# A change to a kernel

A Trainium2 kernel in Tile. Each change is traced through the code before it is run; then its result is given, and at the end why.

## The inputs

From the reference program:

~~~python
D_MODEL = 2048
BATCH = 1
SEQ = 256
DEPTH = 1
HEAD_DIM = 128
ATTN_Q_HEADS = 16
ATTN_KV_HEADS = 4
ATTN_GROUP = ATTN_Q_HEADS // ATTN_KV_HEADS
IDX_HEADS = 16
IDX_DIM = 64
TOPK_MAX = 256
Q_BLOCK = 128
RET_HEADS = 8
RET_QK_DIM = 128
RET_V_DIM = 256
RET_CHUNK = 128
ROPE_BASE = 10000.0
D_FF = 4 * D_MODEL
EPS = 1e-6
ATTN_W = ATTN_Q_HEADS * HEAD_DIM
KV_W = ATTN_KV_HEADS * HEAD_DIM
IDX_Q_W = IDX_HEADS * IDX_DIM
RET_QK_W = RET_HEADS * RET_QK_DIM
RET_V_W = RET_HEADS * RET_V_DIM
IN_SPLITS = (ATTN_W, KV_W, KV_W, IDX_Q_W, IDX_DIM, IDX_HEADS,
             RET_QK_W, RET_QK_W, RET_V_W, RET_V_W, D_MODEL, D_MODEL)
D_IN = ATTN_W + 2 * KV_W + IDX_Q_W + IDX_DIM + IDX_HEADS + 2 * RET_QK_W + 2 * RET_V_W + 2 * D_MODEL
kernel_name = "hybrid_dsa_retention_gated_block"
_drawn_inputs = setup_inputs
def setup_inputs(seed: int = 0) -> dict:
    key = jax.random.key(seed)
    ks = jax.random.split(key, 14)
    def w(k, shape, fan_in):
        return jax.random.normal(k, shape, jnp.float32) * fan_in ** -0.5
    def gain(k, shape):
        return 1.0 + 0.02 * jax.random.normal(k, shape, jnp.float32)
    return {
        "x": jax.random.normal(ks[0], (BATCH, SEQ, D_MODEL), jnp.float32),
        "ln1_g": gain(ks[1], (DEPTH, D_MODEL)),
        "w_in": w(ks[2], (DEPTH, D_MODEL, D_IN), D_MODEL),
        "q_norm_g": gain(ks[3], (DEPTH, HEAD_DIM)),
        "k_norm_g": gain(ks[4], (DEPTH, HEAD_DIM)),
        "ret_gn_g": gain(ks[5], (DEPTH, RET_V_W)),
        "ret_gn_b": 0.02 * jax.random.normal(ks[6], (DEPTH, RET_V_W), jnp.float32),
        "w_up_attn": w(ks[7], (DEPTH, ATTN_W, D_MODEL), ATTN_W),
        "w_up_ret": w(ks[8], (DEPTH, RET_V_W, D_MODEL), RET_V_W),
        "w_out": w(ks[9], (DEPTH, D_MODEL, D_MODEL), D_MODEL),
        "ln2_g": gain(ks[10], (DEPTH, D_MODEL)),
        "w_ff1": w(ks[11], (DEPTH, D_MODEL, D_FF), D_MODEL),
        "w_ff2": w(ks[12], (DEPTH, D_FF, D_MODEL), D_FF),
    }
def setup_inputs(seed=0):
    import zlib
    import numpy as np
    out = dict(_drawn_inputs(seed))
    spreads = {}
    factors = {'ln1_g': 2.672,
     'q_norm_g': 8.0,
     'k_norm_g': 8.0,
     'ret_gn_g': 8.0,
     'ret_gn_b': 8.0,
     'ln2_g': 9.87}
    for name, (base, spread) in spreads.items():
        noise = np.random.default_rng([zlib.crc32(name.encode()), seed]).standard_normal(out[name].shape)
        drawn = base * np.exp(spread * noise) if base else spread * noise
        out[name] = __import__('jax').numpy.asarray(drawn.astype(out[name].dtype))
    for name, factor in factors.items():
        out[name] = (out[name] * factor).astype(out[name].dtype)
    return out
~~~

## The kernel

This version passes the check below. Parts that the changes do not touch are left out, as marked.

~~~python
import math
from contextlib import ExitStack, nullcontext
import numpy as np
import concourse.bass as bass
import concourse.tile as tile
from concourse import mybir
from concourse._compat import with_exitstack
F32 = mybir.dt.float32
F32R = mybir.dt.float32r
I32 = mybir.dt.int32
U16 = mybir.dt.uint16
AF = mybir.ActivationFunctionType
ALU = mybir.AluOpType
AX = mybir.AxisListType
P = 128
D = 2048
S = 256
T = S // P
DK = D // P
BN = 512
HD = 128
NKV = 4
GRP = 4
IH = 16
ID = 64
RH = 8
RD = 128
RV = 256
DFF = 4 * D
KC, HC = 4, 2
FG = 8
NG = DFF // (FG * P)
TOPK = min(256, S // 4)
EPS = 1e-6
BIG = 1e30
GONE = -3e38
OFF_AQ, OFF_AK, OFF_AV, OFF_IQ = 0, 2048, 2560, 3072
OFF_RQ, OFF_RK, OFF_RV, OFF_RG, OFF_GA, OFF_GB = 4176, 5200, 6224, 8272, 10320, 12368
IN = 368
IW = 3 * IN
C_ID = 0
C_CM = 128
C_DEC = 256
C_END = 2304
# ... lines 45 to 65 left out
    return c, tab.reshape(P, -1)
def stream():
    b = []
    def cols(key, off, n):
        b.extend(((key, i), "w_in", 0, DK, off + i * BN, BN) for i in range(n))
    cols("AK", OFF_AK, 1)
    b += [(("I", i), "w_in", 0, DK, OFF_IQ + i * IN, IN) for i in range(3)]
    cols("AV", OFF_AV, 1)
    cols("AQ", OFF_AQ, 4)
    cols("RQ", OFF_RQ, 2)
    cols("RK", OFF_RK, 2)
    for key, off in (("GA", OFF_GA), ("GB", OFF_GB)):
        for u in range(2):
            for q, (k0, i) in QUARTERS.items():
                b += [((q, (key, u), h), "w_in", k0 + h * KC, KC, off + (2 * u + i) * BN, BN) for h in range(HK // KC)]
    b += [(("UA", i), "w_up_attn", 0, DK, i * BN, BN) for i in range(4)]
    cols("RG", OFF_RG, 4)
    cols("RV", OFF_RV, 4)
    b += [(("UR", i), "w_up_ret", 0, DK, i * BN, BN) for i in range(4)]
    b += [(("O", i), "w_out", 0, DK, i * BN, BN) for i in range(4)]
    b += [(("F1", i), "w_ff1", 0, DK, i * BN, BN) for i in (1, 0)]
    for g in range(1, NG):
        for q, (k0, i) in QUARTERS.items():
            b += [((q, g, h), "w_ff1", k0 + h * KC, KC, g * FG * P + i * BN, BN) for h in range(HK // KC)]
    for g in range(NG):
        for i in range(D // BN):
            b += [(("F2", g, i, h), "w_ff2", g * FG + h * KC, KC, i * BN, BN) for h in F2_HALVES]
    return b
HK = DK // 2
QUARTERS = {"A": (0, 0), "B": (0, 1), "C": (HK, 1), "D": (HK, 0)}
X11, X12, X22, G5, G6, G3, G7, X21 = 0, 1, 2, 3, 4, 5, 6, 6
PRODUCTS = ((X11, "A"), (G5, "A"), (G7, "B"), (G3, "C"), (G6, "C"), (X12, "D"), (X22, "D"))
ORDER = (0, 1, 3, 2, 4, 5, 6)
SUMS = {3: ("A", "B", 0), 6: ("A", "B", 1), 9: ("B", "C", 0), 12: ("B", "C", 1),
        15: ("C", "A", 0), 18: ("C", "A", 1), 22: ("D", "C", 0), 25: ("D", "C", 1)}
TIED = {(("GA", 0), ("A", "B", 1)): 4, (("GA", 0), ("B", "C", 0)): 8, (("GA", 1), ("B", "C", 0)): 2, (("GA", 1), ("B", "C", 1)): 4,
        (1, ("A", "B", 1)): 4, (1, ("B", "C", 0)): 4, (1, ("C", "A", 0)): 4}
F2_HALVES = (1, 0)
F2_COLS = [(i, h) for h in F2_HALVES for i in range(2)] + [(i, h) for i in range(2, D // BN) for h in F2_HALVES]
def merged(g):
    f = iter([("F2", g - 1, i, h, s) for i, h in F2_COLS for s in range(KC // HC)])
    out = []
    for n, p in enumerate(ORDER):
        for h in range(HK // KC):
            out += [("Q", g, n, h, s) for s in range(KC // HC)]
            out.append(next(f))
        if p == 4:
            out.append(next(f))
    return out + list(f)
PAIR = (("UR", 0), ("UR", 1))
OPAIR = (("O", 0), ("O", 1))
OTILES = {"A": (OPAIR[0], 0), "B": (OPAIR[1], 0), "C": (OPAIR[1], 1), "D": (OPAIR[0], 1)}
OSUMS = {2: ("A", "B"), 5: ("B", "C"), 8: ("C", "A"), 12: ("D", "C")}
OMIX = [("S", 0, 0), ("S", 0, 1), (OPAIR[0], 2, 0), (OPAIR[0], 2, 1), ("S", 1, 0), ("S", 1, 1), ("S", 2, 0), ("S", 2, 1),
        ("S", 3, 0), ("S", 3, 1), (OPAIR[0], 3, 0), ("S", 4, 0), ("S", 4, 1), (OPAIR[0], 3, 1), ("S", 5, 0), ("S", 5, 1),
        (OPAIR[1], 2, 0), (OPAIR[1], 2, 1), ("S", 6, 0), ("S", 6, 1), (OPAIR[1], 3, 0), (OPAIR[1], 3, 1)]
PARTS = ((0, 1), (2,), (3,))
F1_PARTS = ((1, (0, 1, 2)), (0, (0,)), (1, (3,)), (0, (1, 2, 3)))
BESIDE = {"GA": "UA", "GB": "RG"}
def beside(key, u):
    f = iter([((BESIDE[key], 2 * u + i), h, s) for i in (1, 0) for h in range(DK // KC) for s in range(KC // HC)])
    begin = (key, u) == ("GA", 0)
    out = [next(f) for _ in range(4 if begin else 0)]
    for n, p in enumerate(ORDER):
        for h in range(HK // KC):
            out += [("Q", (key, u), n, h, s) for s in range(KC // HC)]
            if not begin or 2 * n + h not in (0, 10, 13):
                out.append(next(f))
        if p == 4:
            out.append(next(f))
    return out + list(f)
@with_exitstack
def block_kernel(ctx, tc, cst, rot, xt, gains, w, x, ret_gn_g, ret_gn_b, out):
    nc = tc.nc
    x, out = x[0], out[0]
    cp = ctx.enter_context(tc.tile_pool(name="cp", bufs=1))
    wp = ctx.enter_context(tc.tile_pool(name="wp", bufs=1))
    rp = ctx.enter_context(tc.tile_pool(name="rp", bufs=1, side="right"))
    sp = ctx.enter_context(tc.tile_pool(name="sp", bufs=1, side="right"))
    px = ctx.enter_context(tc.tile_pool(name="px", bufs=1, side="right"))
    ap = [ctx.enter_context(tc.tile_pool(name="a0", bufs=1)), tc.alloc_tile_pool(name="a1", bufs=1, reuse_waits="tile")]
    ep = tc.alloc_tile_pool(name="ep", bufs=1, side="right", reuse_waits="tile")
    dp = ctx.enter_context(tc.tile_pool(name="dp", bufs=1, space=bass.MemoryType.DRAM))
    PS = {}
    def banks(**n):
        for pool in reversed(list(PS.values())):
            pool.release()
        PS.clear()
        for name, bufs in n.items():
            PS[name] = tc.alloc_tile_pool(name=name + str(len(uid)), bufs=bufs, space=bass.MemoryType.PSUM, reuse_waits="tile")
        uid.append(0)
    uid = [0]
    ONE = dict(pm=4, pt=2, pa=2)
    TWO = dict(pf=4, pq=3, pt=1)
    THREE = dict(pq=4, pf=4)
    banks(**ONE)
    W_NORM, W_SOFT, W_GN, W_CROSS, W_ROWS, W_LAST, W_QUERY, W_PROBS, W_INDEX = 3, 5, 7, 8, 7, 6, 5, 5, 5
    n_stg, n_mid, n_sm = 8, {"ep": 12, "e4": 20, "e5": 14}, 24
    late = {"ep": ep, "stg": ep}
    n_stage = [0]
    def nm(s):
        uid[0] += 1
        return f"{s}_{uid[0]}"
    def stage(shape=(P, BN)):
        n_stage[0] += 1
        pool, bufs = (late["stg"], 2 if late["stg"] is not late.get("f2") else 4) if n_stage[0] % 4 == 0 and "stg" in late else (sp, n_stg - 2)
        return pool.tile(list(shape), F32, tag="stg", name=nm("stg"), bufs=bufs)
    def mid(shape, dtype=F32):
        return late["ep"].tile(list(shape), dtype, tag="mid", name=nm("mid"), bufs=n_mid[late["ep"].name])
    def small(w):
        return sp.tile([P, w], F32, tag="small", name=nm("small"), bufs=n_sm)
    def psum_t():
        return PS["pt"].tile([P, BN], F32, tag="pt", name=nm("pt"))
    def psum_a():
        return PS["pa"].tile([P, BN], F32, tag="pa", name=nm("pa"))
    def act_pair(slot):
        a = ap[slot].tile([P, DK, 2, S], F32R, tag="act", name=nm("act"))
        return a[:, :, 0, :], a[:, :, 1, :], a
    work = []
    def step():
        for g in list(work):
            if next(g, work) is work:
                work.remove(g)
    def drain():
        while work:
            step()
    gT = cp.tile([P, 2 * DK + 2], F32, name="gT")
    nc.scalar.dma_start(gT, gains)
    g1, g2 = gT[:, 0:DK], gT[:, DK:2 * DK]
    gq, gk = gT[:, 2 * DK:2 * DK + 1], gT[:, 2 * DK + 1:2 * DK + 2]
    xts = px.tile([P, DK, S], F32, tag="big2", name="xts")
    nc.scalar.dma_start(xts[:, :1, :], xt[:, :1, :])
    xsb = [stage() for _ in range(T * 4)]
    csb = cp.tile([P, C_DEC], F32, name="csb")
    ident = csb[:, C_ID:C_ID + P]
    cmk = csb[:, C_CM:C_CM + P]
    warm = cp.tile([P, P], F32, name="warm")
    nc.vector.memset(warm, 0.0)
    wps = psum_a()
    for _ in range(11):
        nc.tensor.matmul(wps[:, :P], warm, warm, start=True, stop=True)
    wout = small(8)
    nc.scalar.activation(wout, warm[:, :8], AF.Copy)
    nc.vector.memset(warm, 1.0)
    at, B, use, off = {}, {}, [], 0
    for key, name, _, nk, _, n in stream():
        B[key] = (nk, n)
        for h in range(nk // KC):
            at[key, h] = (w[off:off + KC * P * n].rearrange("(p c n) -> p c n", p=P, c=KC), n)
            if name != "w_ff2" and key[0] not in QUARTERS and key[0] not in BESIDE.values() and key not in PAIR + OPAIR and key[0] != "F1":
                use += [(z, h, s) for s in range(KC // HC) for z in {("AK", 0): (), ("I", 0): (("AK", 0), key)}.get(key, (key,))]
            off += KC * P * n
        if key == ("RG", 3):
            use += [z for gate in BESIDE for u in range(2) for z in beside(gate, u)]
        if key == PAIR[-1]:
            use += [(z, h, s) for part in PARTS for z in PAIR for h in part for s in range(KC // HC)]
        if key == OPAIR[-1]:
            use += OMIX
        if key == ("F1", 0):
            use += [(("F1", i), h, s) for i, part in F1_PARTS for h in part for s in range(KC // HC)]
    for g in range(1, NG):
        use += merged(g)
    use += [("F2", NG - 1, i, h, s) for i, h in F2_COLS for s in range(KC // HC)]
    def tile_of(item):
        if item[0] == "Q":
            return (PRODUCTS[ORDER[item[2]]][1], item[1], item[3]), 0
        if item[0] == "F2":
            return item[:4], 0
        if item[0] == "S":
            return OTILES[PRODUCTS[ORDER[item[1]]][1]]
        return item[0], item[1]
    def sum_of(item):
        if item[0] == "Q":
            one = SUMS.get(4 * item[2] + 2 * item[3] + item[4])
            if one:
                return [((x, item[1], one[2]), 0) for x in one[:2]]
        if item[0] == "S":
            return [OTILES[x] for x in OSUMS.get(2 * item[1] + item[2], ())]
        return []
    loads, first_use, last_use = [], [], {}
    for i, item in enumerate(use):
        for key in [tile_of(item)] + sum_of(item):
            last_use[key] = i
            if key not in loads[-64:]:
                loads.append(key)
                first_use.append(i)
    one, two = loads.index((("B", ("GA", 0), 1), 0)), loads.index((("UA", 1), 2))
    loads.insert(two, loads.pop(one))
    first_use.insert(two, min(first_use.pop(one), first_use[two]))
    assert one > two and len(loads) == len(set(loads)) == len(at)
    raws, parts, lows = {}, {}, []
    next_load, next_split, now, second_w, n_second = [0], [0], [0], [0], [0]
    quarter, fourth, slots = {}, set(), [-1] * 4
    def ring(key):
        return key[0][0] in BESIDE.values() or (key[0][0] == "F2" and key[0][1] < NG - 1)
    LOAD_AHEAD, SPLIT_AHEAD = 8, 2
    HT = KC // HC
    XROWS = (3, 5, 6, 7)
    def load(i):
        key = loads[i]
        src, n = at[key]
        if ring(key):
            r = raws[key] = late["rawc"][:, second_w[0] % 2]
            second_w[0] += 1
        else:
            j = min(range(4), key=lambda z: slots[z])
            pool, tag, bufs = rp, f"raw{j}", 1
            if key[0][0] in QUARTERS:
                phase = type(key[0][1])
                quarter[phase] = quarter.get(phase, 0) + 1
# ... lines 276 to 279 left out
            r = raws[key] = pool.tile([P, KC, BN], F32, tag=tag, name=nm("raw"), bufs=bufs)
        if i >= 2 * DK // KC:
            nc.sync.dma_start(r[:, :, :n], src)
        elif i % 2:
# ... lines 284 to 295 left out
    def split(i):
        item = use[i]
        key, h = tile_of(item), item[-1]
# ... lines 299 to 304 left out
        pool, bufs = wp, 3
        if i % 4 == 3 and "f1" in late and (late["f1_to"] is None or i < late["f1_to"]):
            pool, bufs = late["f1"], 1
            fourth.add(i)
        hi = pool.tile([P, HC, BN], F32R, tag="whi", name=nm("whi"), bufs=bufs)
        lo = pool.tile([P, HC, BN], F32R, tag="wlo", name=nm("wlo"), bufs=bufs)
# ... lines 311 to 316 left out
    def room(i):
        if ring(loads[i]):
            return second_w[0] - n_second[0] // HT < 2
        return loads[i][0][0] in QUARTERS or min(slots) < next_split[0]
    def depth(i):
        j = i + (3 - i) % 4
        return SPLIT_AHEAD + (j in fourth or (j == i + 3 and "f1" in late and (late["f1_to"] is None or j < late["f1_to"])))
    def ahead(i):
        while True:
            while next_load[0] < len(loads) and first_use[next_load[0]] <= i + LOAD_AHEAD and room(next_load[0]):
                load(next_load[0])
                next_load[0] += 1
            if next_split[0] >= min(len(use), i + depth(i) + 1):
                break
            n_second[0] += ring(tile_of(use[next_split[0]]))
            split(next_split[0])
            next_split[0] += 1
    def weights(what):
        i = now[0]
        assert use[i] == what, (use[i], what)
        now[0] += 1
        ahead(i)
        return parts.pop(i)
    def run_block(key, act, before=None, ps=None, k0=0, k1=None):
        nk, n = B[key]
        ps = ps or [PS["pm"].tile([P, BN], F32, tag="pm", name=nm("pm")) for _ in range(T)]
        for k in range(k0, k1 or nk):
            if k % HC == 0:
                ws = weights((key, k // KC, k % KC // HC))
            if before:
                before(k)
            step()
            products(ps, [p[:, :n] for p in (ws[0][:, k % HC], ws[1][:, k % HC])], [act(k, t) for t in range(T)], k == 0, k == nk - 1)
        return [p[:, :n] for p in ps]
    def products(ps, ws, xs, first, last, skip=False):
        hi, lo = ws
        for p, (h, l) in zip(ps, xs):
            d = p[:, :hi.shape[-1]]
            nc.tensor.matmul(d, h, hi, start=first, stop=False, skip_group_check=skip)
            nc.tensor.matmul(d, h, lo, start=False, stop=False, skip_group_check=skip)
            nc.tensor.matmul(d, l, hi, start=False, stop=last, skip_group_check=skip)
    def of(a):
        return lambda k, t: tuple(z[:, k, t * P:(t + 1) * P] for z in a[:2])
    def rsqrt(v, n, mul):
        a, y, u = small(n), small(n), small(n)
        nc.vector.tensor_scalar(a, v, mul, EPS, op0=ALU.mult, op1=ALU.add)
        nc.vector.tensor_scalar(y.bitcast(I32), a.bitcast(I32), -0.5, float(0x5F3759DF), op0=ALU.mult, op1=ALU.add)
        for _ in range(3):
            nc.vector.tensor_tensor(u, y, y, op=ALU.mult)
            nc.vector.scalar_tensor_tensor(u, u, -0.5, a, op0=ALU.mult, op1=ALU.mult)
            nc.vector.scalar_tensor_tensor(y, u, 1.5, y, op0=ALU.add, op1=ALU.mult)
        return y
    def split_into(act, k0, nk, t, ps):
        src = ps.rearrange("p (c i) -> p c i", c=nk)
        hi = act[0][:, k0:k0 + nk, t * P:(t + 1) * P]
        lo = act[1][:, k0:k0 + nk, t * P:(t + 1) * P]
        nc.scalar.activation(hi, src, AF.Copy)
        nc.vector.tensor_tensor(lo, src, hi.bitcast(F32), op=ALU.subtract)
    def split_pair(dst, src):
        nc.scalar.activation(dst[0], src, AF.Copy)
        nc.vector.tensor_tensor(dst[1], src, dst[0].bitcast(F32), op=ALU.subtract)
    def interleaved(a):
        return a.bitcast(U16).rearrange("p (j h) -> p h j", h=2)
    def planes(a):
        return a.bitcast(U16).rearrange("p (h j) -> p h j", h=2)
    def turned(src, halves, wait, tied=False, dst=None, mirror=None):
# ... lines 383 to 387 left out
        for _ in range(wait):
            yield
        with tc.issue_after(late["split"]):
            if dst is None or len(dst.shape) == 2:
                nc.scalar.activation(interleaved(halves if dst is None else dst), planes(mirror), AF.Copy)
            else:
                nc.scalar.activation(dst.bitcast(U16).rearrange("p c (i h) -> p h c i", h=2), planes(mirror).rearrange("p h (c i) -> p h c i", i=P), AF.Copy)
    def turn_in(act, k0, t, src, tile_for, wait, land=W_CROSS, tied=False, mirror=None):
        for _ in range(wait):
            yield
        halves = tile_for((P, BN))
        yield from turned(src, halves, land, tied, mirror=mirror)
        split_into(act, k0, 4, t, halves)
    hT = act_pair(0)
    ss1 = small(T * 4)
    def prepare(k):
        for c in range(k + 2 if k else 0, min(k + 3, DK)):
            g, src = g1[:, c:c + 1], xts[:, c, :]
            nc.scalar.activation(hT[0][:, c, :], src, AF.Copy, scale=g)
            nc.vector.scalar_tensor_tensor(hT[1][:, c, :], src, g, hT[0][:, c, :].bitcast(F32),
                                           op0=ALU.mult, op1=ALU.subtract)
    def squares(k):
        if k == 6:
            nc.sync.dma_start(csb, cst[:, :C_DEC])
        for i in {8: (0, 1), 10: (2, 3), 11: (4, 5), 13: (6, 7)}.get(k, ()):
            nc.scalar.activation(xsb[i], xsb[i], AF.Square, accum_out=ss1[:, i:i + 1])
    psK, psI = ([PS["pm"].tile([P, BN], F32, tag="pm", name=nm("pm")) for _ in range(T)] for _ in range(2))
    for k in range(0, DK, HC):
        run_block(("AK", 0), of(hT), before=lambda c: (prepare(c), squares(c)), ps=psK, k0=k, k1=k + HC)
        psI = run_block(("I", 0), of(hT), ps=psI, k0=k, k1=k + HC)
    ss = small(T)
    nc.vector.tensor_reduce(ss, ss1.rearrange("p (t i) -> p t i", t=T), axis=AX.X, op=ALU.add)
    r1 = cp.tile([P, T], F32, name="r1")
    nc.vector.tensor_copy(r1, rsqrt(ss, T, 1.0 / D))
    rows = [r1[:, t:t + 1] for t in range(T)]
    rho = cp.tile([P, 1], F32, name="rho")
    nc.vector.reciprocal(rho, rows[0])
    nc.vector.tensor_tensor(rho, rho, rows[1], op=ALU.mult)
    def evict(dst, ps, t, func=AF.Copy):
        nc.scalar.activation(dst, ps, func, scale=rows[t])
    def evicted(ps, t):
        a = stage()
        evict(a, ps, t)
        return a
    def query_scales(ps, r):
        hs = small(4 * T)
        for t in range(T):
            sq = stage()
            nc.scalar.activation(sq, ps[t], AF.Square, scale=rows[t])
            nc.vector.tensor_reduce(hs[:, 4 * t:4 * t + 4], sq.rearrange("p (h d) -> p h d", h=4), axis=AX.X, op=ALU.add)
            yield
        y = rsqrt(hs, 4 * T, 1.0 / HD)
        for t in range(T):
            c = slice(4 * t, 4 * t + 4)
            nc.vector.tensor_scalar(r[:, c], y[:, c], rows[t], HD ** -0.5, op0=ALU.mult, op1=ALU.mult)
# ... lines 443 to 455 left out
    kT = ep.tile([P, NKV, S], F32, tag="kT", name="kT")
    vv = px.tile([P, 2, T, NKV * HD], F32R, tag="big2", name="vv")
    gqk = cp.tile([P, 1], F32, name="gqk")
    nc.vector.tensor_tensor(gqk, gq, gk, op=ALU.mult)
    def key_heads(tiles):
        yield from row_heads(tiles)
        for _ in range(W_NORM):
            yield
        for t, a in enumerate(tiles):
            work.append(key_tile(t, a))
    def key_tile(t, a):
        for _ in range(2 * t):
            yield
        halves = ep.tile([P, BN], F32, tag="halves", name=nm("halves"), bufs=2)
        yield from turned(a, halves, W_CROSS + 2)
        nc.scalar.activation(kT[:, :, t * P:(t + 1) * P], halves.rearrange("p (h i) -> p h i", h=4), AF.Copy, scale=gqk)
    work.append(key_heads([evicted(psK[t], t) for t in range(T)]))
    iqs = ep.tile([P, T, IW], F32, tag="big", name="iqs")
    turned_iq = set()
    def index_tile(t, half):
        for _ in range(t if half else 4 + 2 * t):
            yield
        if "iqT" not in late:
            late["ik2"] = mid([P, T, 2, ID])
            late["iqT"] = ep.tile([P, IH // 2, S], F32, tag="a1", name="iqT")
        c = IH // 4
        dst = late["iqT"][:, half * c:(half + 1) * c, t * P:(t + 1) * P]
        yield from turned(iqs[:, t, half * BN:(half + 1) * BN], stage(), W_INDEX + t if half else W_CROSS, dst=dst)
        turned_iq.add((t, half))
    for i in range(3):
        ps = run_block(("I", i), of(hT)) if i else psI
        for t in range(T):
            evict(iqs[:, t, i * IN:(i + 1) * IN], ps[t], t)
# ... lines 489 to 491 left out
    def indexer():
        ik2, iqT = late["ik2"], late["iqT"]
        iw = cp.tile([P, T, IH], F32, name="iw")
# ... lines 495 to 497 left out
        for _ in range(3):
            yield
        ps = psum_t()
# ... lines 501 to 504 left out
        def logits(t, h0):
            n = (t + 1) * P
            per = BN // n
            banks = [z() for z in (psum_a, psum_t) for _ in range(2)]
            for a in range(2 * per):
                for e in range(2):
                    c = a % per * n
                    nc.tensor.matmul(banks[a // per * 2 + e][:, c:c + n],
                                     iqT[e * ID:(e + 1) * ID, h0 // 2 + a, t * P:(t + 1) * P],
                                     ikT[e * ID:(e + 1) * ID, :n], start=True, stop=True)
            rl = [stage() for _ in banks]
            for r, b in zip(rl, banks):
# ... lines 517 to 519 left out
        for t, h0, needs in ((1, 0, {(1, 0)}), (0, 0, {(0, 0), (0, 1)}), (1, IH // 2, {(1, 1)})):
            while not needs <= turned_iq:
                yield
            for _ in range(0 if t else 2):
# ... lines 524 to 546 left out
        for t in range(T):
            n = (t + 1) * P
            m = ep.tile([P, n], F32, tag=f"mb{t}", name=f"mb{t}")
# ... lines 550 to 554 left out
        keys = late["keys"] = ep.tile([P, 2, NKV, S], F32R, tag="a1", name="keys")
# ... lines 556 to 559 left out
    work.append(indexer())
    ps = run_block(("AV", 0), of(hT))
    for t in range(T):
        evict(vv[:, 0, t, :], ps[t], t)
# ... lines 564 to 566 left out
    def query_tile(j, t, ps, r):
        halves = stage()
        yield from turned(ps, halves, W_QUERY + (j == 0) + t, mirror=stage())
        q = halves.rearrange("p (h i) -> p h i", h=GRP)
        if t:
            q = [mid([P, GRP, P], F32R) for _ in range(2)]
            split_pair(q, halves.rearrange("p (h i) -> p h i", h=GRP))
        for _ in range(2 if t or not j else 1):
            yield
        work.append(attend_tile(j, t, q, r))
    def attend_tile(j, t, qT, r):
        while "keys" not in late:
            yield
        keys = late["keys"]
# ... lines 581 to 584 left out
        for h0 in range(0, GRP, per):
            s = mid([P, per, n])
            ps = psum_a()
            for a in range(per):
                d = ps[:, a * n:(a + 1) * n]
                if t:
                    products([d], [keys[:, z, j, :] for z in range(2)], [[z[:, h0 + a, :] for z in qT]], True, True)
                else:
                    nc.tensor.matmul(d, qT[:, h0 + a, :], kT[:, j, :n], start=True, stop=True)
            nc.vector.tensor_tensor(s, ps.rearrange("p (a s) -> p a s", a=per),
                                    mb[t].unsqueeze(1).to_broadcast([P, per, n]), op=ALU.add)
# ... lines 596 to 606 left out
        for _ in range(W_SOFT):
            yield
        pTs = []
        by_dma = not t and j < NKV - 1
        if by_dma:
            halves = ep.tile([P, BN], F32, tag="halves", name=nm("halves"), bufs=2)
# ... lines 613 to 626 left out
        yield
        po = psum_a()
        for c, pT in enumerate(pTs):
            products([po], pT, [tuple(vv[:, a, c, j * HD:(j + 1) * HD] for a in range(2))], c == 0, c == t)
        split_into(oT, GRP * j, GRP, t, po)
    for j in range(NKV):
        ps = run_block(("AQ", j), of(hT))
        r = cp.tile([P, GRP * T], F32, name=nm("r"))
        tiles = [query_tile(j, t, ps[t], r) for t in range(T)]
        for z in tiles:
            next(z)
        work.extend(tiles)
        work.append(query_scales(ps, r))
    rqkd = dp.tile([P, 2, 2, T, BN], F32, name="rqkd")
    mgd, sgbd, sgd = (dp.tile([P, T, D], F32, name=z) for z in ("mgd", "sgbd", "sgd"))
    late["n_rot"] = late["scaled"] = 0
    def rotated(a, t, which, i):
        last = (which, i) == (1, 1)
        for _ in range(2 * t if last else (6, 5, 3)[2 * which + i]):
# ... lines 646 to 660 left out
        for _ in range(W_LAST if last else 2 * t):
            yield
        if not last:
            halves = e2.tile([P, BN], F32, tag="halves", name=nm("halves"), bufs=2)
        yield from turned(b, halves, W_CROSS if which == 0 else 6)
        nc.gpsimd.dma_start(rqkd[:, which, i, t], halves)
    def forms_h():
        diag, ps = stage((P, P)), psum_t()
        nc.vector.tensor_scalar(diag, ident, rho, None, op0=ALU.mult)
        nc.tensor.matmul(ps[:, :P], warm, diag, start=True, stop=True)
        nc.scalar.activation(ratio, ps[:, :P], AF.Copy)
        yield
        X2 = late["X2"] = gp.tile([P, 2, HK, P], F32, tag="g3", name="X2")
        def whole(d, t, half):
            hi, lo = (hT[a][:, half * HK:half * HK + HK, t * P:(t + 1) * P].bitcast(F32) for a in range(2))
            nc.vector.tensor_tensor(d, hi, lo, op=ALU.add)
        def put(g, d, a, b):
            nc.vector.tensor_tensor(d, a, b, op=ALU.subtract)
            nc.scalar.activation(g[0], d, AF.Copy)
            yield
            nc.vector.tensor_tensor(g[1], d, g[0].bitcast(F32), op=ALU.subtract)
            for _ in range(5):
                yield
        for half in range(2):
            whole(X2[:, half], 1, half)
            yield
            for q in range(0, HK, 4):
                z = X2[:, half, q:q + 4]
                nc.vector.tensor_tensor(z, z, ratio.unsqueeze(1).to_broadcast([P, 4, P]), op=ALU.mult)
                yield
        late["X2 made"] = True
        whole(X1, 0, 0)
        for _ in range(2):
# ... lines 694 to 698 left out
        for _ in range(2):
# ... lines 700 to 702 left out
        late["G3"] = gp.tile([P, 2, HK, P], F32R, tag="g3", name="G3")
        yield from put([late["G3"][:, a] for a in range(2)], tmp, tmp, X1)
        late["forms"] = True
    def scaled(b):
        assert late["X2 made"]
        late["scaled"] = b + 1
        z = late["X2"][:, b // 2, b % 2 * 4:b % 2 * 4 + 4]
        hi, lo = (hT[a][:, 4 * b:4 * b + 4, P:] for a in range(2))
        nc.scalar.activation(hi, z, AF.Copy)
        nc.vector.tensor_tensor(lo, z, hi.bitcast(F32), op=ALU.subtract)
    for which, key in ((0, "RQ"), (1, "RK")):
        for i in range(2):
            last = (which, i) == (1, 0)
            ps = run_block((key, i), of(hT), before=(lambda k: scaled(k // 4 - 1) if k in (4, 8, 12) else None) if last else None)
            if which == i == 0:
                drain()
                ep.release()
                gp = tc.alloc_tile_pool(name="gp", bufs=1, reuse_waits="tile")
                spare = [gp.tile([P, HC, BN], F32R, tag=z, name="spare_" + z) for z in ("whi", "wlo")]
                G = gp.tile([P, 3, 2, HK, P], F32R, name="G")
                late["stg"] = e2 = tc.alloc_tile_pool(name="e2", bufs=1, side="right", reuse_waits="tile")
                del late["stg"]
                ratio = e2.tile([P, P], F32, name="ratio")
                X1, tmp = (e2.tile([P, HK, P], F32, name=nm("X1")) for _ in range(2))
                late["rtab"] = e2.tile([P, 2, T, 2, RD], F32, name="rtab")
                late["rawc"] = px.tile([P, 2, KC, BN], F32, tag="big2", name="rawc")
# ... lines 729 to 740 left out
    def form_h(f, k):
        if f == G3:
            return tuple(late["G3"][:, a, k, :] for a in range(2))
        if f >= G5:
            f -= f > G3
            return tuple(G[:, f - G5, a, k, :] for a in range(2))
        t, k0 = {X11: (0, 0), X12: (0, HK), X22: (1, HK)}[f]
        return tuple(hT[a][:, k0 + k, t * P:(t + 1) * P] for a in range(2))
    def first(item, b, e, form, put):
        _, g, n, h, s = item
        p = ORDER[n]
        ws = weights(item)
        step()
        own = (p, h, s) in [(0, 0, 0), (1, 0, 0), (2, 0, 0), (6, 0, 0)]
        to = {3: 1, 4: 2, 5: 0}.get(p, p)
        if own:
            b[p] = PS["pq"].tile([P, BN], F32, tag="pq", name=nm("pq"))
        for c in range(HC):
            products([b[to]], (ws[0][:, c], ws[1][:, c]), [form(PRODUCTS[p][0], h * KC + s * HC + c)], own and c == 0,
                     (h, s, c) == (HK // KC - 1, HT - 1, HC - 1), True)
        if (h, s) != (HK // KC - 1, HT - 1):
            return
# ... lines 763 to 778 left out
    def branch(item, act):
        (_, i), h, s = item
        ws = weights(item)
        step()
        if (h, s) == (0, 0):
            acc[i] = [PS["pf"].tile([P, BN], F32, tag="pf", name=nm("pf")) for _ in range(T)]
        for c in range(HC):
            k = h * KC + s * HC + c
            products(acc[i], (ws[0][:, c], ws[1][:, c]), [act(k, t) for t in range(T)], k == 0, k == DK - 1)
    def gated(u, done, ready):
        for t, i in list(ready):
            if done[i] == DK // HC:
                z = ready.pop((t, i))
                with tc.issue_after(lows[-1]):
                    nc.vector.tensor_tensor(z, acc[2 * u + i][t], z, op=ALU.mult)
                nc.gpsimd.dma_start(mgd[:, t, (2 * u + i) * BN:(2 * u + i + 1) * BN], z)
    def silu(i):
        for t in range(T):
            z = stage()
            evict(z, acc[i][t], t, AF.Sigmoid)
            nc.vector.scalar_tensor_tensor(z, acc[i][t], rows[t], z, op0=ALU.mult, op1=ALU.mult)
            nc.gpsimd.dma_start(sgd[:, t, i * BN:(i + 1) * BN], z)
    for gate, u in ((z, u) for z in BESIDE for u in range(2)):
        b, e, ready, done = {}, {}, {}, [0, 0]
        def put(*ys):
            for (t, i), z, src in ys:
                evict(z, src, t, AF.Sigmoid)
                if gate == "GA":
                    ready[t, i] = z
                else:
                    nc.gpsimd.dma_start(sgbd[:, t, (2 * u + i) * BN:(2 * u + i + 1) * BN], z)
        for item in beside(gate, u):
            if item[0] == "Q":
                if "f2" not in late:
                    while late["n_rot"] < T or "forms" not in late:
                        step()
                    e2.release()
                    late["f2"] = e3 = tc.alloc_tile_pool(name="e3", bufs=1, side="right", reuse_waits="tile")
                first(item, b, e, form_h, put)
            else:
                branch(item, of(oT if gate == "GA" else hT))
                i = item[0][1] - 2 * u
                done[i] += 1
                if gate == "GB" and done[i] == DK // HC:
                    silu(item[0][1])
            gated(u, done, ready)
        assert not ready
    drain()
    for z in ("f1", "f2", "f1_to"):
# ... lines 828 to 832 left out
    late["ep"] = late["stg"] = e4 = tc.alloc_tile_pool(name="e4", bufs=1, side="right", reuse_waits="tile")
    rqT = e4.tile([P, RH, S], F32, tag="rqT", name="rqT")
    rk = px.tile([P, RH * (S + 2 * P)], F32, tag="big2", name="rk")
    rkT = rk[:, :RH * S].rearrange("p (h s) -> p h s", h=RH)
    dec = rk[:, RH * S:].rearrange("p (h z i) -> p h z i", h=RH, z=2)
    def decayed(j, am):
        h0 = 2 * j
        for _ in range((16, 8, 8, 1)[j]):
            yield
        psA = [psum_a() for _ in range(T)]
        for t, ps in enumerate(psA):
            n = S - t * P
            for a in range(2):
                nc.tensor.matmul(ps[:, a * n:(a + 1) * n], rkT[:, h0 + a, t * P:(t + 1) * P], rqT[:, h0 + a, t * P:], start=True, stop=True)
        for t, ps in enumerate(psA):
            w = T - t
# ... lines 849 to 852 left out
    def retain(j, gb, rv, sg, am):
        for _ in range(2):
            yield
        ys = []
        for t in range(T):
            psy = psum_a()
            for a in range(2):
                c = slice(a * RV, (a + 1) * RV)
                for u in range(t + 1):
                    m = slice((a * (T - u) + t - u) * P, (a * (T - u) + t - u + 1) * P)
                    products([psy[:, c]], [v[:, c] for v in rv[u]], [[z[:, m] for z in am[u]]], u == 0, u == t)
            y = stage()
            nc.scalar.activation(y, psy, AF.Copy)
# ... lines 866 to 868 left out
    def halves(shape):
        return e4.tile(list(shape), F32, tag="halves", name=nm("halves"), bufs=2)
# ... lines 871 to 894 left out
    for j in range(4):
# ... lines 896 to 913 left out
        work.append(decayed(j, am))
        ps = run_block(("RV", j), of(hT))
        rv = []
        for t in range(T):
# ... lines 918 to 921 left out
        work.append(retain(j, gb, rv, sg, am))
    mT = act_pair(0)
    pair = {}
    def kept(shape):
        return sp.tile(list(shape), F32, tag="stg", name=nm("stg"), bufs=n_stg - 2)
    def gates(i):
        ms = [mid([P, BN]) for _ in range(T)]
        for t, m in enumerate(ms):
            nc.gpsimd.dma_start(m, mgd[:, t, i * BN:(i + 1) * BN])
            nc.gpsimd.dma_start(sgb[:, t, i * BN:(i + 1) * BN], sgbd[:, t, i * BN:(i + 1) * BN])
        return ms
    for part in PARTS[:-1]:
        for _, i in PAIR:
            pair[i] = run_block(("UR", i), of(rT), ps=pair.get(i), k0=part[0] * KC, k1=(part[-1] + 1) * KC)
    drain()
    e4.release()
    late["f2"] = ctx.enter_context(tc.tile_pool(name="f2", bufs=1, side="right", reuse_waits="tile"))
    og = [late["f2"].tile([P, 2, 2, KC, P], F32R, tag="rawb", name=nm("og"), bufs=2) for _ in range(2)]
    late["ep"] = late["stg"] = e5 = tc.alloc_tile_pool(name="e5", bufs=1, side="right", reuse_waits="tile")
    sgb = px.tile([P, T, D], F32, tag="big2", name="sgb")
    mss = [gates(z) for z in range(2)]
    whole = {}
    def turn_whole(i, t, src):
        for _ in range(2 + 2 * t):
            yield
        halves = mid((P, BN))
        yield from turned(src, halves, W_CROSS)
        split_into(mT, 4 * i, 4, t, halves)
        whole[t, i] = halves
    def out_forms():
# ... lines 952 to 965 left out
    for i in range(4):
        ms = mss[i] if i in pair else gates(i)
        ps = run_block(("UR", i), of(rT), ps=pair.get(i), k0=PARTS[-1][0] * KC if i in pair else 0)
        for t, m in enumerate(ms):
            g = sgb[:, t, i * BN:(i + 1) * BN]
# ... lines 971 to 974 left out
            elif i < 3:
                work.append(turn_in(mT, 4 * i, t, m, mid, 2 + 2 * t))
            else:
                tails.append(turn_in(mT, 4 * i, t, m, kept, 0, 7, mirror=kept((P, BN))))
                next(tails[-1])
    x2 = px.tile([P, T, D], F32, tag="big2", name="x2")
    for t in range(T):
# ... lines 982 to 987 left out
    late["f1"] = ctx.enter_context(tc.tile_pool(name="f1", bufs=1, reuse_waits="tile"))
    late["stg"] = late["f2"]
    sums = dp.tile([P, T, D], F32, name="sums")
    ss2 = cp.tile([P, T * 4], F32, name="ss2")
    xf = late["f1"].tile([P, 2, len(PRODUCTS), HK, P], F32R, tag="xf", name="xf")
    xr = []
    def both(i, src, n=1, cols=slice(None)):
        hi, lo = (xf[:, a, i:i + n, cols, :] for a in range(2))
        nc.scalar.activation(hi, src, AF.Copy)
        nc.vector.tensor_tensor(lo, src, hi.bitcast(F32), op=ALU.subtract)
    crossed = [0] * 4
    def cross(i, t):
        for _ in range((2 if i < 3 else 1) + t):
            yield
        half, c0 = divmod(4 * i, HK)
        while not xr:
            yield
        yield from turned(x2[:, t, i * BN:(i + 1) * BN], stage(), W_ROWS, dst=xr[half][:, t, c0:c0 + 4, :].rearrange("p c s -> p (c s)"))
        crossed[i] += 1
    def scaled_rows(i):
        half, c0 = divmod(4 * i, HK)
        while crossed[i] < T or "across" not in late:
            yield
        for k in range(4):
            z = xr[half][:, :, c0 + k, :]
            nc.vector.scalar_tensor_tensor(z, z, g2[:, 4 * i + k:4 * i + k + 1], late["across"], op0=ALU.mult, op1=ALU.mult)
    def next_norm(i):
        yield from scaled_rows(i)
        yield
        half, c0 = divmod(4 * i, HK)
        for t in range(T):
            both(((X11, X21), (X12, X22))[half][t], xr[half][:, t:t + 1, c0:c0 + 4, :], 1, slice(c0, c0 + 4))
    def forms():
        late["rawc"] = px.tile([P, 2, KC, BN], F32, tag="big2", name="rawc")
        ga, gb = (late["rawc"][:, j].rearrange("p c n -> p (c n)").rearrange("p (a k s) -> p a k s", a=2, k=HK) for j in range(2))
        sub = lambda d, a, b: nc.vector.tensor_tensor(d, a, b, op=ALU.subtract)
        sub(ga[:, 0], xr[0][:, 1], xr[1][:, 1])
        both(G5, ga[:, 0:1])
        for _ in range(5):
            yield
        sub(gb[:, 0], xr[0][:, 0], ga[:, 0])
        both(G6, gb[:, 0:1])
        for _ in range(5):
            yield
        sub(gb[:, 1], xr[1][:, 0], gb[:, 0])
        both(G3, gb[:, 1:2])
        for _ in range(5):
            yield
        sub(xr[0][:, 1], xr[0][:, 1], xr[0][:, 0])
        late["g7"] = xr[0][:, 1:2]
    def spread_rs():
        diag = stage((P, S))
        for t in range(T):
            nc.vector.tensor_scalar(diag[:, t * P:(t + 1) * P], ident, rs[:, t:t + 1], None, op0=ALU.mult)
        for _ in range(3):
            yield
        ps, across = psum_t(), stage((P, S))
        nc.tensor.matmul(ps[:, :S], warm, diag, start=True, stop=True)
        nc.scalar.activation(across, ps[:, :S], AF.Copy)
        late["across"] = across.rearrange("p (t s) -> p t s", t=T)
    def out_form(f, k):
        if f in (X11, X12, X22):
            t, k0 = {X11: (0, 0), X12: (0, KC), X22: (1, KC)}[f]
            return tuple(mT[a][:, k0 + k, t * P:(t + 1) * P] for a in range(2))
        f = {G5: 0, G6: 1, G3: 2, G7: 3}[f]
        return tuple(og[f // 2][:, f % 2, a, k] for a in range(2))
    def block_of(t, i):
        return x2[:, t, i * BN:(i + 1) * BN]
    def out_mixed():
        b, e = {z: PS["pm"].tile([P, BN], F32, tag="pm", name=nm("pm")) for z in (0, 1, 6, 2)}, {}
        add = lambda d, a, c, op=ALU.add: nc.vector.tensor_tensor(d, a, c, op=op)
        pss = [b[0], b[6]], [b[1], b[2]]
        for item in OMIX:
            ws = weights(item)
            if item[0] != "S":
                (_, i), h, q = item
                for c in range(HC):
                    step()
                    for t in range(T):
                        products([pss[i][t]], (ws[0][:, c], ws[1][:, c]), [of(mT)(h * KC + q * HC + c, t)],
                                 (t, i, h, q, c) == (1, 0, 2, 0, 0), (i, h, q, c) == (1, 3, 1, 1), True)
                continue
            _, n, q = item
            step()
            p = ORDER[n]
            to = {3: 1, 4: 2, 5: 0}.get(p, p)
            for c in range(HC):
                products([b[to]], (ws[0][:, c], ws[1][:, c]), [out_form(PRODUCTS[p][0], q * HC + c)],
                         p < 3 and (q, c) == (0, 0), (p, q, c) in ((5, 1, 1), (6, 1, 1)), True)
            if not q:
                continue
            if p < 3:
                e[p] = stage()
                nc.scalar.activation(e[p], b[p], AF.Copy)
            if p == 1:
                add(e[1], e[1], e[0], ALU.subtract)
                add(block_of(1, 1), block_of(1, 1), e[1])
            elif p == 4:
                add(e[0], b[2], e[0], ALU.subtract)
                add(e[2], e[0], e[2], ALU.subtract)
                add(block_of(1, 0), block_of(1, 0), e[0], ALU.subtract)
                add(block_of(0, 1), block_of(0, 1), e[2])
            elif p == 6:
                yield pss[0]
        yield pss[1]
    mixed_out = out_mixed()
    for i in range(4):
        ps = next(mixed_out) if i < 2 else run_block(("O", i), of(mT))
        if i == 1:
            xr.extend(late["f2"].tile([P, T, HK, P], F32, tag="rawb", name=nm("xr"), bufs=2) for _ in range(2))
        for t in range(T):
            z = block_of(t, i)
            nc.vector.tensor_tensor(z, ps[t], z, op=ALU.add)
            junk = stage()
            nc.scalar.activation(junk, z, AF.Square, accum_out=ss2[:, 4 * t + i:4 * t + i + 1])
            nc.scalar.dma_start(sums[:, t, i * BN:(i + 1) * BN], z)
            if i < 3:
                work.append(cross(i, t))
        if i == 2:
            ss = small(T)
            nc.vector.tensor_reduce(ss, ss2.rearrange("p (t i) -> p t i", t=T)[:, :, :3], axis=AX.X, op=ALU.add)
            rs = cp.tile([P, T], F32, name="rs")
            nc.vector.tensor_copy(rs, rsqrt(ss, T, 1.0 / (3 * BN)))
            work.append(spread_rs())
            for k in range(3):
                work.append(next_norm(k))
    drain()
    hid = act_pair(0)
    q2 = cp.tile([P, T], F32, name="q2")
    def norm_end():
        yield from next_norm(3)
        yield from forms()
        ss = small(T)
        nc.vector.tensor_reduce(ss, ss2.rearrange("p (t i) -> p t i", t=T), axis=AX.X, op=ALU.add)
        rec = small(T)
        nc.vector.reciprocal(rec, rs)
        nc.vector.tensor_tensor(rec, rec, rsqrt(ss, T, 1.0 / D), op=ALU.mult)
        nc.vector.tensor_tensor(q2, rec, rec, op=ALU.mult)
    for t in range(T):
        work.append(cross(3, t))
    work.append(norm_end())
    def squared(y, src):
        nc.scalar.activation(y, src, AF.Relu)
        nc.scalar.activation(y, y, AF.Square)
        return y
    def put(*new):
        for (t, i), z, src in new:
            ys[t, i] = squared(z, src)
        for (t, i), _, _ in new:
            hidden(g, t, i)
    def form(f, k):
        return tuple(xf[:, a, f, k, :] for a in range(2))
    def hidden(g, t, i):
        act, y = [z[:, g % 2 * FG:] for z in hid[:2]], ys.pop((t, i))
        wait, room, land = (1 + 2 * t, spread if g or not i else stage, 7 if g or i else 4 + t)
        if g and not i:
            wait, land = {1: ((7, 6), (2, 7)), NG - 1: ((3, 4), (0, 2))}.get(g, ((4, 9), (1, 8)))[t]
        work.append(turn_in(act, 4 * i, t, y, room, wait, land, g > 0))
    def spread(shape):
        return late["f2"].tile(list(shape), F32, tag="stg", name=nm("halves"), bufs=4)
    blocks = ((X11, X21), (X12, X22))
    ys = {}
    up = {}
    for i, part in F1_PARTS:
        up[i] = run_block(("F1", i), lambda k, t: form(blocks[k // HK][t], k % HK), ps=up.get(i),
                          k0=part[0] * KC, k1=(part[-1] + 1) * KC)
        if part[-1] < DK // KC - 1:
            continue
        for t in range(T):
# ... lines 1157 to 1165 left out
    def last_block(ws, h, s):
        g, i = NG - 1, D // BN - 1
        final.append((ws, h * KC + s * HC))
        ends = [(0, slice(0, BN), final[-1:])]
        if len(final) == FG // HC:
            ends += [(1, c, final) for c in (slice(0, BN // 2), slice(BN // 2, BN))]
        for t, cols, items in ends:
            ps, z = (z[t][:, cols] for z in (acc[i], acc["x", i]))
            if cols.start:
                ps = PS["pq"].tile([P, BN], F32, tag="pq", name=nm("pq"))[:, cols]
            for w2, k0 in items:
                for c in range(HC):
                    n = [k for _, k in final].index(k0) * HC + c
                    products([ps], (w2[0][:, c, cols], w2[1][:, c, cols]), [of(hid)(g % 2 * FG + k0 + c, t)], n == 0, n == FG - 1)
            if len(final) == FG // HC:
                nc.vector.scalar_tensor_tensor(z, ps, q2[:, t:t + 1], z, op0=ALU.mult, op1=ALU.add)
                nc.scalar.dma_start(out[t * P:(t + 1) * P, i * BN:(i + 1) * BN][:, cols], z)
    def second(item):
        _, g, i, h, s = item
        ws = weights(item)
        step()
        if (h, s) == (F2_HALVES[0], 0):
            acc[i] = [PS["pf"].tile([P, BN], F32, tag="pf", name=nm("pf")) for _ in range(T)]
# ... lines 1189 to 1192 left out
        ps = acc[i]
        if (g, i) == (NG - 1, D // BN - 1):
            last_block(ws, h, s)
            return
        for c in range(HC):
            k = h * KC + s * HC + c
            products(ps, (ws[0][:, c], ws[1][:, c]), [of(hid)(g % 2 * FG + k, t) for t in range(T)],
                     (h, s, c) == (F2_HALVES[0], 0, 0), (h, s, c) == (F2_HALVES[-1], HT - 1, HC - 1))
        if (h, s) == (F2_HALVES[-1], HT - 1):
# ... lines 1202 to 1222 left out
_INS = ["x", "ret_gn_g", "ret_gn_b"]
_OUTS = [((1, S, D), "float32")]
def kernel(**inputs):
# ... lines 1226 to 1228 left out
    arrays, args = {}, []
    xt = np.asarray(inputs["x"])[0].reshape(S, DK, P).transpose(2, 1, 0)
    cols = [np.asarray(inputs[n])[0].reshape(-1, P).T for n in ("ln1_g", "ln2_g", "q_norm_g", "k_norm_g")]
    tiles = []
    for _, name, k0, nk, c0, n in stream():
# ... lines 1234 to 1238 left out
    for name, a in named:
        a = np.ascontiguousarray(a)
        arrays[f"in_{name}_dram"] = a
        args.append(nc.dram_tensor(f"in_{name}_dram", a.shape, mybir.dt.from_np(a.dtype), kind="ExternalInput").ap())
    for i, (shape, dtype) in enumerate(_OUTS):
        dt = mybir.dt.from_np(np.dtype(dtype))
        args.append(nc.dram_tensor(f"out_{i}_dram", shape, dt, kind="ExternalOutput").ap())
# ... lines 1246 to 1251 left out
~~~

## The check

Each version is built for the chip and then run in the instruction-level simulator with its race detector on. The run must end, and the outputs must be finite and agree with the reference within bounds. A version can fail by a data race, a semaphore race, a deadlock, NaN or inf, wrong values, a read of memory that it has not written, or a refusal by the build. The simulator fills memory that was never written with NaN and refuses most reads of bytes that still belong to an earlier tile. Tile gives a tile its slot at its first write; tiles of one tag take their slots in the order in which the code first writes them, while other ready work may be reordered; a deadlock over slots is found when the kernel is built.

## Change 1, to the kernel above

~~~diff
--- before.py
+++ after.py
@@ -116,9 +116,8 @@
 OPAIR = (("O", 0), ("O", 1))
 OTILES = {"A": (OPAIR[0], 0), "B": (OPAIR[1], 0), "C": (OPAIR[1], 1), "D": (OPAIR[0], 1)}
 OSUMS = {2: ("A", "B"), 5: ("B", "C"), 8: ("C", "A"), 12: ("D", "C")}
-OMIX = [("S", 0, 0), ("S", 0, 1), (OPAIR[0], 2, 0), (OPAIR[0], 2, 1), ("S", 1, 0), ("S", 1, 1), ("S", 2, 0), ("S", 2, 1),
-        ("S", 3, 0), ("S", 3, 1), (OPAIR[0], 3, 0), ("S", 4, 0), ("S", 4, 1), (OPAIR[0], 3, 1), ("S", 5, 0), ("S", 5, 1),
-        (OPAIR[1], 2, 0), (OPAIR[1], 2, 1), ("S", 6, 0), ("S", 6, 1), (OPAIR[1], 3, 0), (OPAIR[1], 3, 1)]
+OSTEPS = ("S0", (2, 0), (0, 2), "S1", (2, 1), "S2", "S3", (0, 3), "S4", "S5", (1, 2), "S6", (1, 3), (2, 2), (2, 3))
+OMIX = [("S", int(z[1]), q) if z[0] == "S" else (("O", z[0]), z[1], q) for z in OSTEPS for q in range(2)]
 PARTS = ((0, 1), (2,), (3,))
 F1_PARTS = ((1, (0, 1, 2)), (0, (0,)), (1, (3,)), (0, (1, 2, 3)))
 BESIDE = {"GA": "UA", "GB": "RG"}
@@ -212,7 +211,7 @@
         B[key] = (nk, n)
         for h in range(nk // KC):
             at[key, h] = (w[off:off + KC * P * n].rearrange("(p c n) -> p c n", p=P, c=KC), n)
-            if name != "w_ff2" and key[0] not in QUARTERS and key[0] not in BESIDE.values() and key not in PAIR + OPAIR and key[0] != "F1":
+            if name != "w_ff2" and key[0] not in QUARTERS and key[0] not in BESIDE.values() and key not in PAIR + OPAIR + (("O", 2),) and key[0] != "F1":
                 use += [(z, h, s) for s in range(KC // HC) for z in {("AK", 0): (), ("I", 0): (("AK", 0), key)}.get(key, (key,))]
             off += KC * P * n
         if key == ("RG", 3):
@@ -1056,16 +1055,19 @@
     def out_mixed():
         b, e = {z: PS["pm"].tile([P, BN], F32, tag="pm", name=nm("pm")) for z in (0, 1, 6, 2)}, {}
         add = lambda d, a, c, op=ALU.add: nc.vector.tensor_tensor(d, a, c, op=op)
-        pss = [b[0], b[6]], [b[1], b[2]]
+        pss = [b[0], b[6]], [b[1], b[2]], [psum_a() for _ in range(T)]
         for item in OMIX:
             ws = weights(item)
             if item[0] != "S":
                 (_, i), h, q = item
                 for c in range(HC):
                     step()
+                    k = h * KC + q * HC + c
                     for t in range(T):
-                        products([pss[i][t]], (ws[0][:, c], ws[1][:, c]), [of(mT)(h * KC + q * HC + c, t)],
-                                 (t, i, h, q, c) == (1, 0, 2, 0, 0), (i, h, q, c) == (1, 3, 1, 1), True)
+                        products([pss[i][t]], (ws[0][:, c], ws[1][:, c]), [of(mT)(k, t)],
+                                 (i, k) == (2, 0) or (t, i, h, q, c) == (1, 0, 2, 0, 0), i > 0 and k == DK - 1, True)
+                if i and k == DK - 1:
+                    yield i, pss[i]
                 continue
             _, n, q = item
             step()
@@ -1088,12 +1090,10 @@
                 add(block_of(1, 0), block_of(1, 0), e[0], ALU.subtract)
                 add(block_of(0, 1), block_of(0, 1), e[2])
             elif p == 6:
-                yield pss[0]
-        yield pss[1]
-    mixed_out = out_mixed()
-    for i in range(4):
-        ps = next(mixed_out) if i < 2 else run_block(("O", i), of(mT))
-        if i == 1:
+                yield 0, pss[0]
+        yield 3, run_block(("O", 3), of(mT))
+    for i, ps in out_mixed():
+        if i == 0:
             xr.extend(late["f2"].tile([P, T, HK, P], F32, tag="rawb", name=nm("xr"), bufs=2) for _ in range(2))
         for t in range(T):
             z = block_of(t, i)
~~~

### Trace

1. Hunks in order.
 - `OSTEPS`/`OMIX`: the order of weight items in the w_out stage changes, and the eight items of `("O", 2)` enter the mix.
 - The `use` filter: `("O", 2)` no longer adds its own items.
 - `out_mixed`: a third pair of accumulators from `psum_a()` (tag `pa`, 2 bufs), new start/stop conditions, yields of `(i, banks)`.
 - Its tail and the consumer: `("O", 3)` runs inside the generator, and `xr` (tag `rawb`, pool f2) is created at i == 0 instead of i == 1.

2. Expansion of `OMIX`, two items per step, numbered locally: S0 0-1, O2h0 2-3, O0h2 4-5, S1 6-7, O2h1 8-9, S2 10-11, S3 12-13, O0h3 14-15, S4 16-17, S5 18-19, O1h2 20-21, S6 22-23, O1h3 24-25, O2h2 26-27, O2h3 28-29. A tuple such as `(2, 0)` has `z[0] == "S"` false, so it becomes `(("O", 2), 0, q)`. The total is 30. The old list had 22, followed by 8 for O2, so O3 still starts at 30. Every index used by `i % 4 == 3` and `f1_to` from there on is the same. `assert use[i] == what` meets equal tuples, since the generator walks the same list and `run_block(("O", 3))` follows.

3. Does every raw weight tile arrive before its split? Four slots exist, and `room` wants `min(slots) < next_split[0]`. The line recording a slot's last use is left out; the trace takes it as `last_use`, as `room` implies. With ORDER (0,1,3,2,4,5,6), A is last used at 16 (sum of S4), B at 13, C at 22, D at 23. UR3 leaves the slots at -7, -5, -3, -1.
 - A enters at next_split -6, O2h0 at -4, O0h2 at -2, B at 0 (needed at 6).
 - O2h1 replaces 3 at next_split 4 (needed at 8). C replaces 5 at 6 (needed at 10).
 - O0h3 replaces 9 at 10 (needed at 14). D replaces 13 at 14 (needed at 18).
 - O1h2 replaces 15 at 16 (needed at 20). O1h3 replaces A's 16 at 19 (needed at 24).
 - O2h2 replaces 21 at 22 (needed at 26). O2h3 replaces 22 at 23, O3h0 replaces 23 at 25 (needed at 30), and O3h1 replaces 25 at 27.
 The tightest case has four splits to spare. `first_use <= i + LOAD_AHEAD` opens at 8 while splits run at most 3 ahead, so no load is held back past its split.

4. Are the in-place sums disturbed? `OSUMS` is keyed by `2 * n + q` of S items only; the S items keep their mutual order, and O2 tiles are in no sum. The body of `split` is partly left out. O0h2, O0h3, O1h2 and O1h3 are separate tiles from A to D.

5. Accumulation flags for the new group. `(i, k) == (2, 0)` holds at h 0, q 0, c 0 for both t, so each `pa` bank gets one start. Inside `products` only the hi·hi matmul carries it. The middle trip, k = 7, has neither flag. k = 15 has stop. The Trainium skill's PSUM page says a start clears the bits of the whole bank, so sharing would matter; the new pair has its own banks and does not touch b's.

6. Old groups. b[0] starts at S0 and is copied to e[0] before O0h2 adds to it. b[6] starts at `(t, i, h, q, c) == (1, 0, 2, 0, 0)`, item 4, before S6 adds. b[1] starts at S1 and is copied before p = 3 adds. b[2] starts at S3, is copied to e[2], takes S4, and is read by `add(e[0], b[2], e[0], ...)` before O1h2 at 20. The same sequence held before; the O2 insertions write none of these banks.

7. Banks: `pm` exists only in ONE, which also holds `pt=2, pa=2`; 4+2+2 = 8 banks. Can a second `psum_a` user starve while O2 holds both from item 2 to after item 29? `decayed` and `retain` are behind `drain()` ahead of `e4.release()`. `spread_rs` uses `psum_t`. `turned` is partly left out, but its copy reads `planes(mirror)`, an SBUF tile, and it runs under THREE, which has neither `pt` nor `pa`; it needs no `pa`. `out_forms` is left out and is not guessed at.

8. Is mT written when O2 reads it earlier? O2h0 at item 2 reads k 0-3 for t = 0 and 1. Block 0 comes from `turn_whole`, queued after UR0: 4 waits for t = 1 plus 8 of `W_CROSS`, against 4 steps of UR1, 16 of UR2 and 16 of UR3. Block 1 has 32 steps. Block 2 (O0h2, item 4) had 16 steps of UR3 plus S0, and now four more. Block 3 is first read at item 14: earlier there were 2+4+2+2+2 = 12 steps before it, now 2+4+4+2+4+2+2 = 20. The forms gain time likewise: S1 comes after 10 steps instead of 6.

9. Yields. For O1, k after the inner loop is 12+2+1 = 15 at item 25, giving `yield 1`. O0 reaches 15 at item 15, but `if i` is false, so its yield waits for S6. O2 yields after 29, O3 last. The consumer sees 0, 1, 2, 3, so the partial norm at `i == 2` still has its three ss2 columns. The `ps[t]` from `pa` is read by VectorE with x2 in SBUF: one PSUM input, legal.

10. xr now appears at i == 0. It is the third and fourth tile of `rawb` with 2 bufs, behind the two og tiles. Does a read of og follow its first write? og is read only for G5, G3, G7 and G6, that is S1, S2, S3, S4, items 6 to 17; S5 and S6 take X12 and X22 from mT. The first xr write comes from `cross(0, 0)`, more than two steps after item 23. So every og access precedes it in the code, and the slot can be released.

11. Stage slots, since cross no longer idles at `while not xr`. Order of requests: two junk, cross(0,0) at step 3, cross(0,1) at 4, two junk at 4, cross(1,*) at 7 and 8, two junk at 12, diag, then across and cross(2,*) near 15. Even counted at about 7 steps (`W_ROWS`), a cross tile sees at most about six further requests over 6+4 slots; junk tiles end at their own Square. No write waits for a read placed behind it. e[0..2] are consumed before item 24.

12. `pm` reuse: O3 takes the slots of b[0] and b[6], both read in the i == 0 turn; F1 then takes those of b[1] and b[2], read at i == 1. Every release lies earlier in the code than the request.

13. Weighing: raw slots, flags, banks, operand readiness and yield order all close. The riskiest new access is the xr write over og's slots after the earlier creation; it closes on `out_form`, where S5 and S6 read only mT. The residual risk lies in the left-out parts of `out_forms` and `turned`. The forecast is a pass.

Verdict before the run: it passes the check (chance of passing: 88 in 100).

### Result

The version passed the check. It also gave the right result on a Trainium2 chip.

## Why change 1 passed

A near version read memory that it had not written, or went out of bounds:

~~~text
RuntimeError: Attempt to read data for psum tensor pm_1306_7067 (id: 138) accessed memory that's potentially conflicting with
  - pm_1276_6885 (line 341, id: 134)
~~~

From that version to this one:

~~~diff
--- before.py
+++ after.py
@@ -117,5 +117,5 @@
 OTILES = {"A": (OPAIR[0], 0), "B": (OPAIR[1], 0), "C": (OPAIR[1], 1), "D": (OPAIR[0], 1)}
 OSUMS = {2: ("A", "B"), 5: ("B", "C"), 8: ("C", "A"), 12: ("D", "C")}
-OSTEPS = ("S0", (0, 2), (2, 0), "S1", (1, 2), "S2", "S3", (0, 3), "S4", (1, 3), "S5", (2, 1), "S6", (2, 2), (2, 3))
+OSTEPS = ("S0", (2, 0), (0, 2), "S1", (2, 1), "S2", "S3", (0, 3), "S4", "S5", (1, 2), "S6", (1, 3), (2, 2), (2, 3))
 OMIX = [("S", int(z[1]), q) if z[0] == "S" else (("O", z[0]), z[1], q) for z in OSTEPS for q in range(2)]
 PARTS = ((0, 1), (2,), (3,))
~~~

The easiest thing to break is b[2], which is both the target of product steps and the second accumulator of `pss[1]`. Its only start comes from `p < 3 and (q, c) == (0, 0)` in S3. The plain items of `("O", 1)` never start it: their condition is true only for `(i, k) == (2, 0)` or `(t, i, h, q, c) == (1, 0, 2, 0, 0)`. `OSTEPS` puts `(1, 2)` after S5, so S3 has started b[2], `e[2]` has copied it, and `add(e[0], b[2], e[0], ALU.subtract)` has read the S4 sum before O1 adds.

The near version put `(1, 2)` straight after S1. Its t = 1 matmul was then the first write of b[2], with `start=False`, in a slot that UR3 had just used. An accumulating matmul reads what stands there, and the simulator refused it. The message names no array entry; likely `pm_1306_7067` is b[2] and `pm_1276_6885` a UR tile in its bank. The PSUM page states the rule: without the first flag a matmul adds wherever an earlier one left the bit set.

The new `pa` pair is started at `(i, k) == (2, 0)`. In the weight ring every tile has at least four splits to spare. `xr` is first written after S4, the last reader of `og`.

The trace in hindsight. The forecast was right. Step 6 decided it: b[2] starts at S3 and is read after S4, "before O1h2 at 20"; this is the order that the near version broke. Step 5 closed the new `pa` group.

The recount agrees: 30 items, slot ends 16, 13, 22 and 23 for A to D, 20 steps before item 14, k = 15 at item 25.

Step 3 took the slot bookkeeping from left-out lines. Step 7 placed `turned`'s bank use without its body, and steps 8 and 12 leaned on unprinted parts of `out_forms` and the bank changes. The pass settles those doubts for the simulator, and the right result on the chip agrees.

To carry over. When accumulation items are reordered over shared PSUM tiles, find for each tile the first matmul in the new order and check that it is the one with `start=True`, and that every read of an intermediate sum comes before the next group adds to it.
